# A change to a kernel

A Trainium2 kernel in raw Bass. Each change is traced through the code before it is run; then its result is given, and at the end why.

## The inputs

From the reference program:

~~~python
D_MODEL = 1024
BATCH = 1
SEQ = 256
DEPTH = 2
DEC_BATCH = 1
DEC_SEQ = 32
PAST_LEN = 256
CHUNK = 64
N_AB_LAYERS = (DEPTH + 1) // 2
N_RET_LAYERS = DEPTH // 2
EPS = 1e-6
GLA_HEADS = 4
GLA_DK = 64
GLA_DV = 128
GLA_QK = GLA_HEADS * GLA_DK
A_WIDTH = GLA_HEADS * GLA_DV
GLA_GATE_RANK = 16
GLA_TAU = 16.0
A_COLS = 2 * GLA_QK + A_WIDTH + GLA_GATE_RANK + A_WIDTH
A_SPLITS = [GLA_QK, 2 * GLA_QK, 2 * GLA_QK + A_WIDTH, 2 * GLA_QK + A_WIDTH + GLA_GATE_RANK]
RWKV_HEADS = 8
RWKV_N = 64
B_WIDTH = RWKV_HEADS * RWKV_N
RWKV_DECAY_LORA = 64
RWKV_A_LORA = 64
RWKV_GATE_LORA = 128
RWKV_GN_EPS = 64e-5
B_COLS = 3 * B_WIDTH + RWKV_DECAY_LORA + RWKV_A_LORA + RWKV_GATE_LORA
B_SPLITS = [B_WIDTH, 2 * B_WIDTH, 3 * B_WIDTH, 3 * B_WIDTH + RWKV_DECAY_LORA,
            3 * B_WIDTH + RWKV_DECAY_LORA + RWKV_A_LORA]
RET_HEADS = 4
RET_DK = D_MODEL // RET_HEADS
RET_DV = 2 * D_MODEL // RET_HEADS
RET_QK = RET_HEADS * RET_DK
RET_V = RET_HEADS * RET_DV
D_FF = 2816
~~~

The reference program's inputs, by name, type and shape:

~~~text
x_prompt: float32 [1, 256, 1024]
x_sample: float32 [1, 32, 1024]
state_gla: float32 [1, 1, 4, 64, 128]
state_rwkv: float32 [1, 1, 8, 64, 64]
state_shift: float32 [1, 1, 1, 1792]
state_ret: float32 [1, 1, 4, 256, 512]
norm_mix: float32 [2, 1024]
norm_ffn: float32 [2, 1024]
norm_final: float32 [1024]
ab_w_in: float32 [1, 1024, 3344]
ab_w_out: float32 [1, 1024, 1024]
gla_w_gate2: float32 [1, 16, 256]
gla_b_gate: float32 [1, 256]
gla_norm: float32 [1, 128]
rwkv_mu: float32 [1, 1792]
rwkv_w0: float32 [1, 512]
rwkv_w2: float32 [1, 64, 512]
rwkv_a0: float32 [1, 512]
rwkv_a2: float32 [1, 64, 512]
rwkv_g2: float32 [1, 128, 512]
rwkv_k_k: float32 [1, 512]
rwkv_k_a: float32 [1, 512]
rwkv_r_k: float32 [1, 8, 64]
rwkv_gn_g: float32 [1, 512]
rwkv_gn_b: float32 [1, 512]
ret_w_in: float32 [1, 1024, 6144]
ret_gn_g: float32 [1, 2048]
ret_gn_b: float32 [1, 2048]
ret_w_out: float32 [1, 2048, 1024]
ffn_w1: float32 [1, 1024, 2816]
ffn_w3: float32 [1, 1024, 2816]
ffn_w2: float32 [1, 2816, 1024]
moe_router: float32 [1, 1024, 8]
moe_w1: float32 [1, 8, 1024, 2816]
moe_w3: float32 [1, 8, 1024, 2816]
moe_w2: float32 [1, 8, 2816, 1024]
~~~

## The kernel

This version passes the check below. Parts that the changes do not touch are left out, as marked.

~~~python
from contextlib import ExitStack
import numpy as np
import concourse.bass as bass
from concourse import mybir
from concourse.alu_op_type import AluOpType as ALU
ACT = mybir.ActivationFunctionType
F32 = mybir.dt.float32
I32 = mybir.dt.int32
AX_X = mybir.AxisListType.X
P = 128
D, KD = 1024, 8
TP, TS = 256, 32
# ... lines 13 to 15 left out
GROUPS = [(0, 128), (128, 128), (256, 32)]
DFF = 2816
KF = DFF // P
NEXP = 8
QA, KA, VA, GA, OGA = 0, 256, 512, 1024, 1040
B0 = 1552
RB, KB, VB, LORA = B0, B0 + 512, B0 + 1024, B0 + 1536
RING = 3
RINGX = 6
CAP = 88
TILES = 96
MAX_ROUNDS = -(-T // CAP)
ZEROED = 16 * (6 + 1 + NEXP * MAX_ROUNDS)
EPS = 1e-6
SMALL_LOADS = 8
def const_layout():
    at, n = {}, 0
    for name, w in (("ident", 128), ("ones", 128), ("heads", 128), ("incl_t", 256), ("strict_incl_t", 256),
                    ("strict", 128), ("scan", T), ("chunk", 4), ("ident64", 64), ("cos", T), ("sin", T),
                    ("ret_mask", 4 * 256), ("ret_k", 3 * 4), ("ret_q", 4 * 32), ("cols", 128), ("before", 128)):
# ... lines 36 to 70 left out
    put("cols", np.tile(np.arange(P)[None], (P, 1)))
# ... lines 72 to 84 left out
class Tally:
    def __init__(self, sem, name=""):
        self.sem, self.name, self.base, self.k, self.i, self.per = sem, name, 0, 0, None, 0
    def enter(self, i, per):
        self.base, self.k, self.i, self.per = self.base + self.k, 0, i, per
# ... lines 90 to 97 left out
    def made(self, ins, n=1):
        ins.then_inc(self.sem, n)
        self.k += n
        return ins
    def wait(self, eng, d=0):
        eng.wait_ge(self.sem, self.value(d))
    def next(self, eng, n=1):
        self.k += n
        eng.wait_ge(self.sem, self.value())
    def link(self, eng, ins):
# ... lines 108 to 114 stand in the diff
    rw_plain rw_state_put rw_tok rw_bkx rw_scores rw_scored rw_q rw_squared rw_power rw_grown rw_grow rw_evac
    rw_akv rw_x rw_gh rw_ghs rw_bonus rw_mn rw_z rw_yi rw_mns rw_state rw_step rw_zs rw_ys rw_final rw_y
    rw_mean rw_root shifts_turned mixed abo_added ffn_silu ffn_made ffn_added ret_osb ret_mean ret_osq ret_var
    ret_evac ret_root ret_vturned ret_rotated ret_kturned ret_scores ret_vtok ret_ktok ret_states ret_att
    ret_state_in ret_o ret_stated_p ret_stated_s reto_added ret_done logits frames_turned picked placed
# ... lines 120 to 126 stand in the diff
RW_PER = dict(unit_used=3, rw_evac=3, rw_ksq=1, rw_ksum=1, rw_state_in=1, rw_state_turned=1, rw_feats=1, rw_turned=3,
              rw_plain=1, rw_state_put=1, rw_tok=3, rw_bkx=3, rw_scores=3, rw_scored=3, rw_q=1, rw_squared=12, rw_power=12,
              rw_grow=12, rw_grown=12, rw_akv=1, rw_x=1, rw_gh=1, rw_ghs=1, rw_mn=3, rw_z=1, rw_yi=1, rw_mns=3, rw_step=8,
              rw_state=9, rw_zs=1, rw_ys=1, rw_final=1, rw_y=1, rw_mean=1, rw_ysq=1, rw_var=1, rw_bonus=1, rw_kroot=1,
              rw_yis=1, rw_out=1, rw_centred=1, rw_root=1, dve_chain=17)
FFN_PER = dict(unit_used=6, first_block=6, ffn_made=6, ffn_silu=6)
DOWN_PER = dict(unit_used=3)
# ... lines 134 to 140 stand in the diff
def program(nc, a, o):
    with ExitStack() as ctx:
        layer0 = ExitStack()
        def sb(name, shape, where=ctx, dt=F32):
            return where.enter_context(nc.sbuf_tensor(name, shape, dt))
        ps = ctx.enter_context(nc.psum_tensor("ps", [P, 8, 512], F32))
        sem = {}
        for name in SEMAPHORES.split():
            sem[name] = ctx.enter_context(nc.semaphore(name))
        x_arrived = [ctx.enter_context(nc.semaphore(f"expert_weights_arrived_{s}")) for s in range(RINGX)]
        arrived = [ctx.enter_context(nc.semaphore(f"weights_arrived_{s}")) for s in range(RING)]
        ring = sb("ring", [P, RING, KD * 256])
        const = sb("const", [P, const_layout()[1]])
        rows = sb("rows", [P, 2, P])
# ... lines 155 to 161 left out
        def K(name, lo=0, n=None):
            at, w = const_layout()[0][name]
            return const[:, at + lo:at + (w if n is None else lo + n)]
# ... lines 165 to 231 left out
        R = ExitStack()
# ... lines 233 to 247 left out
        X = ExitStack()
        xring = sb("xring", [P, RINGX, 3 * D], X)
        htok = sb("htok", [P, 3, D], X)
        top = sb("top", [P, 3, 8], X)
        topi = sb("topi", [P, 3, 8], X, mybir.dt.uint32)
        topf = sb("topf", [P, 3, 8], X)
        prob = sb("prob", [P, 3, NEXP], X)
        pick = sb("pick", [P, 3, NEXP + 1], X)
        gate = sb("gate", [P, 3, NEXP], X)
        place = sb("place", [P, 3, NEXP + 1], X)
        small = sb("small", [P, 16], X)
        counts = sb("counts", [P, NEXP], X)
        rounds = sb("rounds", [1, 2], X, I32)
# ... lines 261 to 272 stand in the diff
        final_row = hT[0:1, :, :].rearrange("p k t -> p (k t)")[:, 0:D]
        final_w = yT[:, :, :].rearrange("p k t -> p (k t)")[:, 0:D]
        giveT = hT[0:CAP, KD - 1, :]
        yq = yT[0:TILES, :, :].rearrange("p k t -> p (k t)")[:, D:D + 512]
        FINAL_BANKS = (4, 1, 6)
# ... lines 278 to 283 stand in the diff
        W_OUT = a["ab_w_out"][0].rearrange("(k p) n -> p k n", p=P)
        W1, W3, W2, W_RET, W_RETO = (a[n][0].rearrange("(k p) n -> p k n", p=P) for n in ("ffn_w1", "ffn_w3", "ffn_w2", "ret_w_in", "ret_w_out"))
        X1, X3, X2 = (a[n][0].rearrange("e (k p) n -> e p k n", p=P) for n in ("moe_w1", "moe_w3", "moe_w2"))
        def norm_columns(r):
            return [V("norm_mix", 0, 8), V("norm_ffn", 0, 8), V("norm_mix", 8, 8), V("norm_ffn", 8, 8)][r]
        def count_rounds(eng):
            return eng.value_load(rounds[0:1, 0:1], min_val=1, max_val=MAX_ROUNDS)
        block = ctx.enter_context(nc.Block())
        @block.sync
        def _(sp):
            used = Tally(sem["unit_used"], "unit_used")
            unit = [0, None, 0]
            def load(parts):
                sent, i, per = unit
                if sent >= RING or i is not None:
                    need = max(sent - RING + 1, 1)
                    sp.wait_ge(sem["unit_used"], need if i is None else i * per + need)
                slot = sent % RING
                for n, (dst, src) in enumerate(parts):
                    sp.dma_start(dst(slot), src).then_inc(arrived[slot], 16)
# ... lines 304 to 306 left out
            sp.dma_start(const[:, 0:256], a["const"][:, 0:256]).then_inc(sem["in_ones"], 16)
            for g in range(2):
                sp.dma_start(xrow[:, g, :], a["x_prompt"][0, g * P:(g + 1) * P, :]).then_inc(sem["in_x"], 16)
            sp.dma_start(xrow[0:TS, 2, :], a["x_sample"][0]).then_inc(sem["in_x"], 16)
            for n, (name, _w) in enumerate(ROWS):
# ... lines 312 to 317 left out
                sp.dma_start(rows[at % P:at % P + w, at // P, :], src.rearrange("(j p) -> j p", p=P)).then_inc(sem["in_rows"], 16)
# ... lines 319 to 368 left out
            sp.wait_ge(sem["slot_free"], RINGX)
            sp.wait_ge(sem["ret_stored"], 32 * 4)
            def half_weights(e, turn, h, parts):
                for q in parts:
                    slot = q % RINGX
                    if (h, q) != (0, 8):
                        sp.wait_ge(sem["slot_free"], turn * TAKEN + (12 * h + q + (2 if (h, q) == (0, 7) else 1)))
                    if q < 8:
                        dst = xring[:, slot, 0:2 * HALF * P].rearrange("p (k n) -> p k n", k=2)
                        src = (X3 if q >= 4 else X1)[bass.ds(e, 1), :, q % 4 * 2:q % 4 * 2 + 2, HALF * P * h:HALF * P * (h + 1)][0]
                    else:
                        k0 = 3 * (q - 8)
                        n = min(3, HALF - k0)
                        dst = xring[:, slot, 0:n * D].rearrange("p (k n) -> p k n", k=n)
# ... lines 383 to 389 stand in the diff
                half_weights(e, turn, 0, range(6, 12))
                half_weights(e, turn, 1, range(12))
                half_weights(sp.snap((turn + 1) % NEXP), turn + 1, 0, range(6))
            half_weights(NEXP - 1, last, 0, range(6, 12))
            half_weights(NEXP - 1, last, 1, range(12))
        @block.tensor
        def _(pe):
            t = {n: Tally(s, n) for n, s in sem.items()}
            unit = [0, None, 0]
            def take():
                k, i, per = unit
                v = 16 * (k // RING + 1)
                pe.wait_ge(arrived[k % RING], v if i is None else i * (16 * per // RING) + v)
                unit[0] += 1
                return k % RING
# ... lines 405 to 411 left out
            def enter(i, per, units):
                for n, p in per.items():
                    t[n].enter(i, p)
                unit[1:] = [i, units]
# ... lines 416 to 424 left out
                    ins = nc.tensor.matmul(ps[:, 7, 0:T], K("ones"), yT[:, k, :], start=k == 0, stop=k == KD - 1)
                t["square_sums"].made(ins)
            pe.wait_ge(sem["in_ones"], 16)
            pe.wait_ge(sem["in_x"], 48)
            for k in range(KD):
                if k >= 4:
                    pe.wait_ge(sem["x_copied"], k - 3)
                for g, (g0, n) in enumerate(GROUPS):
                    ins = nc.tensor.transpose(ps[:, 2 + k % 4, g0:g0 + n], xrow[0:n, g, k * P:(k + 1) * P], K("ident")[0:n, 0:n])
                t["x_turned"].made(ins)
            pe.wait_ge(sem["in_rows"], 16 * len(ROWS))
            nc.tensor.transpose(ps[:, 0, 0:91], rows[0:91, 0, :], K("ident")[0:91, 0:91])
# ... lines 437 to 460 left out
            t["lora_out"].wait(pe)
# ... lines 462 to 464 left out
            with pe.Fori(0, 2) as i:
                enter(i, GLA_PER, 6)
                for b in range(4):
                    if b >= 2:
                        t["gla_evac"].wait(pe, b - 1)
# ... lines 470 to 477 left out
                t["gla_evac"].wait(pe)
                for g, (g0, n) in enumerate(GROUPS):
                    for j, src in enumerate((gf[:, 3, g0:g0 + n], gx[:, 2, g0:g0 + n], gx[:, 3, g0:g0 + n])):
                        ins = nc.tensor.transpose(ps[0:n, 4 + g, j * P:(j + 1) * P], src, K("ident"))
# ... lines 482 to 505 left out
                nc.tensor.matmul(ps[:, 3, 0:T], K("ones"), go[:, 0, :], start=True, stop=True)
# ... lines 507 to 533 left out
                        ins = nc.tensor.transpose(ps[0:n, 5 + g, j * P:(j + 1) * P], src[:, g0:g0 + n], K("ident"))
# ... lines 535 to 649 left out
                    ins = nc.tensor.transpose(ps[:, 2 + s2, 0:P], rst[:, slot, :], K("ident"))
# ... lines 651 to 728 left out
                    ins = nc.tensor.matmul(ps[:, 7, 0:T], K("ones"), ro[:, j, :], start=j == 0, stop=j == 3)
# ... lines 730 to 733 left out
                    ins = nc.tensor.matmul(ps[:, 6, 0:T], K("ones"), rosq[:, j, :], start=j == 0, stop=j == 3)
                t["ret_var"].made(ins)
            def head(first):
                for b in range(12):
                    if b >= 2:
                        t["ret_evac"].wait(pe, b - 1)
# ... lines 740 to 746 left out
                    if b == 8:
                        t["ret_evac"].wait(pe, 8)
# ... lines 749 to 752 left out
                                ins = nc.tensor.transpose(ps[0:n, 4 + g, j * P:(j + 1) * P], rvf[:, j, g0:g0 + n], K("ident"))
# ... lines 754 to 757 left out
                                ins = nc.tensor.transpose(ps[0:n, 2 + g // 2, (2 * (g % 2) + j) * P:(2 * (g % 2) + j + 1) * P], rrot[:, 2 + j, g0:g0 + n], K("ident"))
# ... lines 759 to 792 left out
            for half in range(2):
                for kh in range(2):
                    for j in (2 * half, 2 * half + 1):
# ... lines 796 to 804 left out
                        if j == 1 and kh == 0:
                            ret_var()
                            t["ret_done"].wait(pe, 1)
            pe.wait_ge(sem["reto_added"], 8)
            norm()
            for g, (g0, n) in enumerate(GROUPS):
                for k in range(KD):
                    if g == 0:
                        t["normed"].next(pe)
                    ins = nc.tensor.matmul(ps[0:n, 0, 8 * g:8 * g + 8], hT[:, k, g0:g0 + n], w_router[:, k, :], start=k == 0, stop=k == KD - 1)
                if g == 0:
                    t["slot_free"].made(ins, RINGX)
            t["logits"].made(ins)
            for g, (g0, n) in enumerate(GROUPS):
                for k in range(KD):
                    ins = nc.tensor.transpose(ps[0:n, 1 + 2 * g + k // 4, (k % 4) * P:(k % 4 + 1) * P], hT[:, k, g0:g0 + n], K("ident"))
            t["frames_turned"].made(ins)
# ... lines 822 to 829 stand in the diff
            t["frames_tok"].next(pe)
            for g, (g0, n) in enumerate(GROUPS):
                for k in range(KD):
                    ins = nc.tensor.transpose(ps[0:n, 1 + 2 * g + k // 4, (k % 4) * P:(k % 4 + 1) * P], xT[:, k, g0:g0 + n], K("ident"))
            t["x_turned"].made(ins)
            pe.wait_ge(sem["final_dmas"], 16)
            pe.wait_ge(sem["x_copied"], KD + 1)
# ... lines 837 to 863 stand in the diff
                        for c in range(nb):
                            for x in range(2):
                                k = q % 4 * 2 + x
# ... lines 867 to 875 stand in the diff
                for k in range(0, HALF, 2):
                    pair = range(k, min(k + 2, HALF))
                    if k in (0, 4, 8):
# ... lines 879 to 919 stand in the diff
                    ins = nc.tensor.matmul(ps[0:n, FINAL_BANKS[g] + c, :], giveT[:, g0:g0 + n], yx[:, 512 * c:512 * c + 512], start=True, stop=True)
                t["x_out"].made(ins)
        @block.scalar
        def _(act):
            t = {n: Tally(s, n) for n, s in sem.items()}
            A = nc.scalar.activation
            def enter(i, per):
                for n, p in per.items():
                    t[n].enter(i, p)
# ... lines 929 to 951 left out
            act.wait_ge(sem["x_copied"], KD)
# ... lines 953 to 990 left out
            with act.Fori(0, 2) as i:
# ... lines 992 to 1005 left out
                t["gla_evac"].wait(act)
# ... lines 1007 to 1133 left out
            act.wait_ge(sem["ret_stored"], 32 * 4)
# ... lines 1135 to 1140 left out
            for g, (g0, n) in enumerate(GROUPS):
                ins = A(htok[0:n, g, :], ps[0:n, 1 + 2 * g:3 + 2 * g, :].rearrange("p a n -> p (a n)"), ACT.Copy)
            t["frames_tok"].made(ins)
            t["x_turned"].next(act)
            for g, (g0, n) in enumerate(GROUPS):
                ins = A(xtok[0:n, g, :], ps[0:n, 1 + 2 * g:3 + 2 * g, :].rearrange("p a n -> p (a n)"), ACT.Copy)
                if g < 2:
                    ins.then_inc(sem["x_silu"], 1 + g)
# ... lines 1149 to 1186 stand in the diff
                act.dma_start(o[0][0, g0:g0 + n, :] if g < 2 else o[1][0], htok[0:n, g, :]).then_inc(sem["final_dmas"], 16)
            act.wait_ge(sem["final_dmas"], 16 * 4)
            act.wait_ge(sem["y_stored"], 16 * NEXP)
        @block.vector
        def _(dve):
            t = {n: Tally(s, n) for n, s in sem.items()}
            v = nc.vector
            def enter(i, per):
                for n, p in per.items():
                    t[n].enter(i, p)
# ... lines 1197 to 1199 left out
            def link(ins):
                t["dve_chain"].link(dve, ins)
            def tt(out, x, y, op=ALU.mult):
                return v.tensor_tensor(out, x, y, op)
            def stt(out, x, s, y, op0, op1):
                return v.scalar_tensor_tensor(out=out, in0=x, scalar=s, in1=y, op0=op0, op1=op1)
# ... lines 1206 to 1237 left out
            t["gate_out"].wait(dve)
# ... lines 1239 to 1343 left out
            def rw_masks(p):
# ... lines 1345 to 1353 left out
                t["rw_scored"].wait(dve)
# ... lines 1355 to 1360 left out
            def rw_finish(p):
                t["rw_root"].next(dve)
                t["rw_centred"].wait(dve)
# ... lines 1364 to 1369 left out
            def pair(p, more):
                t["rw_q"].wait(dve)
                for level in range(1, 5):
# ... lines 1373 to 1376 left out
                    t["rw_grown"].wait(dve)
# ... lines 1378 to 1395 left out
                t["rw_mns"].wait(dve)
# ... lines 1397 to 1429 left out
            for b in range(8):
                t["unit_used" if b % 2 else "first_block"].k += 1
                dve.wait_ge(sem["first_block"], 2 + b // 2)
                if b % 2:
                    dve.wait_ge(sem["unit_used"], 1 + 12 + 12 + b // 2 + 1)
# ... lines 1435 to 1460 left out
            def ret_norm(h):
# ... lines 1462 to 1466 left out
                t["ret_centred"].wait(dve)
# ... lines 1468 to 1515 left out
            for half in range(2):
                t["unit_used"].next(dve, 2)
                for b in range(4 * half, 4 * half + 4):
                    if b % 2 == 0:
                        t["unit_used"].next(dve, 1)
                    t["reto_added"].made(tt(xT[:, b, :], ps[:, b % 4, 0:T], xT[:, b, :], ALU.add))
# ... lines 1522 to 1531 stand in the diff
            for g, (g0, n) in enumerate(GROUPS):
                ins = v.tensor_scalar(prob[0:n, g, :], ps[0:n, 0, 8 * g:8 * g + 8], small[0:n, g:g + 1], None, ALU.subtract)
            t["logits_centred"].made(ins)
            t["logits_exp"].next(dve)
            for g, (g0, n) in enumerate(GROUPS):
                ins = v.tensor_reduce(small[0:n, 3 + g:4 + g], prob[0:n, g, :], AX_X, ALU.add)
# ... lines 1538 to 1554 left out
                v.tensor_scalar(pick[0:n, g, 0:NEXP], K("cols", 0, 8)[0:n], topf[0:n, g, 0:1], None, ALU.is_equal)
                ins = v.tensor_scalar(gate[0:n, g, :], K("cols", 0, 8)[0:n], topf[0:n, g, 1:2], None, ALU.is_equal)
            link(ins)
            for g, (g0, n) in enumerate(GROUPS):
                ins = tt(pick[0:n, g, 0:NEXP], pick[0:n, g, 0:NEXP], gate[0:n, g, :], ALU.add)
                tt(small[0:n, 9 + g:10 + g], top[0:n, g, 0:1], top[0:n, g, 1:2], ALU.add)
            t["picked"].made(v.memset(epsb[:, 4:5], 0.0))
            t["picked"].wait(dve)
            for g, (g0, n) in enumerate(GROUPS):
                ins = v.reciprocal(small[0:n, 12 + g:13 + g], small[0:n, 9 + g:10 + g])
            link(ins)
# ... lines 1566 to 1644 stand in the diff
            pool.wait_ge(sem["gla_states"], 2)
            pool.wait_ge(sem["rw_out"], 4)
            pool.wait_ge(sem["shifts_out"], 1)
            for s2, (og, orw, osh) in enumerate(((o[2], o[3], o[4]), (o[6], o[7], o[8]))):
                pool.dma_start(og[0, 0].rearrange("(q h) k v -> (h k) q v", q=2), gla_out[:, :, s2, :]).then_inc(sem["stored"], 16)
                pool.dma_start(orw[0, 0].rearrange("(q h) v k -> (h v) q k", q=4), rw_out[:, :, s2, :]).then_inc(sem["stored"], 16)
                pool.dma_start(osh[0, 0].rearrange("a (j p) -> (a j) p", p=P), shifto[14 * s2:14 * s2 + 14, :]).then_inc(sem["stored"], 16)
            pool.wait_ge(sem["abo_added"], 1)
            nc.gpsimd.memset(yx[:, :], 0.0).then_inc(sem["y_summed"], 1)
            pool.wait_ge(sem["y_summed"], 1)
            with pool.Fori(0, 1 + NEXP * MAX_ROUNDS) as i:
                pool.dma_start(Y_ROWS[bass.ds(i, 1)][0], yx[:, :]).then_inc(sem["stored"], 16)
            pool.wait_ge(sem["stored"], ZEROED)
            pool.wait_ge(sem["normed"], 3 * KD)
            pool.dma_start(rS0[:, :, :], a["state_ret"][0, 0, 0].rearrange("(x k) v -> k x v", x=2)).then_inc(sem["ret_state_in"], 16)
            pool.sem_inc(sem["ret_buffer"], 1)
            def store(i):
                for s2, dst in enumerate((o[5], o[9])):
                    pool.dma_start(dst[0, 0, bass.ds(i, 1)][0].rearrange("(x k) v -> k x v", x=2), rS[:, s2, :, :]).then_inc(sem["ret_stored"], 16)
            with pool.Fori(0, 3) as i:
# ... lines 1665 to 1668 left out
                pool.dma_start(rS0[:, :, :], a["state_ret"][0, 0, bass.ds(i + 1, 1)][0].rearrange("(x k) v -> k x v", x=2)).then_inc(sem["ret_state_in"], 16)
                pool.wait_ge(sem["ret_stored"], i * 32 + 32)
                pool.sem_inc(sem["ret_buffer"], 1)
            pool.wait_ge(sem["ret_stated_p"], 4)
# ... lines 1673 to 1679 stand in the diff
            pool.sem_inc(sem["y_summed"], 1)
            pool.wait_ge(sem["y_summed"], 2)
# ... lines 1682 to 1688 stand in the diff
            pool.wait_ge(sem["y_summed"], 8)
            for g, (g0, n) in enumerate(GROUPS):
                nc.gpsimd.tensor_tensor(ygat[0:n, g, 0, :], ygat[0:n, g, 0, :], ygat[0:n, g, 1, :], ALU.add).then_inc(sem["y_summed"], 1)
            pool.wait_ge(sem["y_summed"], 11)
            for g, (g0, n) in enumerate(GROUPS):
                nc.gpsimd.tensor_tensor(xtok[0:n, g, :], xtok[0:n, g, :], ygat[0:n, g, 0, :], ALU.add).then_inc(sem["y_summed"], 1)
_OUTS = [(1, TP, D), (1, TS, D), (1, 1, 4, 64, 128), (1, 1, 8, 64, 64), (1, 1, 1, 1792), (1, 1, 4, 256, 512),
# ... lines 1696 to 1711 left out
~~~

## The check

Each version is built for the chip and then run in the instruction-level simulator with its race detector on. The run must end, and the outputs must be finite and agree with the reference within bounds. A version can fail by a data race, a semaphore race, a deadlock, NaN or inf, wrong values, a read of memory that it has not written, or a refusal by the build. The simulator fills memory that was never written with NaN and refuses most reads of bytes that still belong to an earlier tile.

## Change 1, to the kernel above

~~~diff
--- before.py
+++ after.py
@@ -108,7 +108,7 @@
         self.made(ins)
         eng.wait_ge(self.sem, self.value())
 SEMAPHORES = """
-    unit_used in_ones in_x in_rows slot_free ret_stored rounds_known normed squares square_sums x_copied
+    unit_used in_ones in_x in_rows slot_free ret_stored routes_known normed squares square_sums x_copied
     x_turned vec_turned first_block in_lora ga_block gate_in gate_blocks lora_in gate_out lora_out lora_mixed
     gla_evac gla_feats gla_scores gla_turned gla_vt gla_kx gla_updates gla_masked gla_states gla_o gla_osq
     gla_osum gla_read rw_ksq rw_ksum rw_ysq rw_var rw_out rw_state_in rw_state_turned rw_feats rw_turned
@@ -120,7 +120,7 @@
     frames_tok final_dmas final_weights x_taken x_out x_give x_h x_read x_y y_stored y_summed x_ready roots in_const
     eps_set lora_raw lora_shifted act_chain gate_log gate_sums gate_exps decay_sums decay_exps gla_root gla_og
     rw_kroot rw_yis rw_centred shifts_out ret_centred ret_buffer logits_centred logits_exp x_silu final_squares
-    final_out dve_chain places_moved stored x_shift
+    final_out dve_chain places_moved stored x_shift x_up x_kept x_rows
 """
 GLA_PER = dict(unit_used=6, gla_evac=6, gla_feats=1, gla_scores=1, gla_turned=3, gla_vt=3, gla_kx=3, gla_updates=3,
                gla_masked=1, gla_states=1, gla_o=1, gla_osq=1, gla_osum=1, gla_read=1, gla_og=1, gla_root=1, dve_chain=12)
@@ -134,7 +134,7 @@
 RET_PER = dict(unit_used=6, first_block=6, ret_done=1, ret_evac=12, ret_vturned=1, ret_rotated=1, ret_kturned=1, ret_scores=1,
                ret_vtok=1, ret_ktok=1, ret_att=1, ret_state_in=16, ret_o=1, ret_states=1, ret_stated_p=1, ret_stated_s=1, ret_osb=1, ret_mean=1,
                ret_osq=1, ret_var=1, ret_centred=1, ret_root=1, ret_buffer=1, dve_chain=5)
-X_PER = dict(x_give=1, x_taken=2, x_h=2, x_y=1, x_shift=1)
+GATHERED = 2
 HALF = KF // 2
 UNITS = [(0, 4), (4, 5), (9, 2)]
 TAKEN = 24
@@ -261,12 +261,13 @@
         take_f = sb("take_f", [P, 3, CAP], X)
         give_f = sb("give_f", [P, 3, CAP], X)
         hx = sb("hx", [P, KD, CAP], X)
+        hx_next = sb("hx_next", [P, NEXP - 1, KD, CAP], X)
         gx_ = sb("gx_", [P, HALF, TILES], X)
         xsil = sb("xsil", [P, 3, 5 * CAP], X)
         yx = sb("yx", [CAP, D], X)
         xtok = sb("xtok", [P, 3, D], X)
         seat = sb("seat", [P, 3, 2, NEXP], X)
-        line = sb("line", [P, 3, 4], X)
+        line = sb("line", [P, 3, 2, 4], X)
         row = sb("row", [P, 3, 2], X, I32)
         share = sb("share", [P, 3, 2], X)
         X.close()
@@ -278,6 +279,7 @@
         LENT = (6, 7, 3)
         UP_AT = (((0, 0), (1, 0), (2, 0)), ((4, 0), (5, 0), (2, 256)))
         ygat = ring[:, :, :].rearrange("p g (j n) -> p g j n", j=2)
+        xt = ring[:, :, :].rearrange("p g (j n) -> p (g j) n", j=2)
         y_rows = nc.dram_tensor("y_rows", ((1 + NEXP * MAX_ROUNDS) * CAP, D), F32, kind="Internal").ap()
         Y_ROWS = y_rows.rearrange("(b s) n -> b s n", s=CAP)
         W_IN = a["ab_w_in"][0].rearrange("(k p) n -> p k n", p=P)
@@ -383,7 +385,7 @@
                         src = X2[bass.ds(e, 1), :, HALF * h + k0:HALF * h + k0 + n, :][0]
                     sp.dma_start(dst, src).then_inc(x_arrived[slot], 16)
             half_weights(0, 0, 0, range(6))
-            sp.wait_ge(sem["rounds_known"], 1)
+            sp.wait_ge(sem["routes_known"], 2)
             last = sp.value_load(rounds[0:1, 1:2], min_val=NEXP - 1, max_val=MAX_ROUNDS * NEXP - 1)
             with sp.Fori(0, last) as turn:
                 e = sp.snap(turn % NEXP)
@@ -822,8 +824,8 @@
             t["picked"].next(pe)
             for g, (g0, n) in enumerate(GROUPS):
                 for g2 in range(g):
-                    nc.tensor.matmul(ps[0:n, 7, 8 * g:8 * g + 8], K("ones", 0, n), pick[:, g2, 0:NEXP], start=g2 == 0, stop=False)
-                nc.tensor.matmul(ps[0:n, 7, 8 * g:8 * g + 8], K("before", 0, n)[0:n], pick[0:n, g, 0:NEXP], start=g == 0, stop=True)
+                    nc.tensor.matmul(ps[:, 7, 8 * g:8 * g + 8], K("ones"), pick[:, g2, 0:NEXP], start=g2 == 0, stop=False)
+                nc.tensor.matmul(ps[:, 7, 8 * g:8 * g + 8], K("before", 0, P)[0:n], pick[0:n, g, 0:NEXP], start=g == 0, stop=True)
             for g, (g0, n) in enumerate(GROUPS):
                 ins = nc.tensor.matmul(ps[:, 7, 32:40], K("ones")[0:n], pick[0:n, g, 0:NEXP], start=g == 0, stop=g == 2)
             t["placed"].made(ins)
@@ -837,27 +839,27 @@
             for c in range(2):
                 ins = nc.tensor.matmul(ps[:, 1 + c, :], K("ones")[0:1], final_row[:, 512 * c:512 * c + 512], start=True, stop=True)
             t["final_weights"].made(ins)
-            pe.wait_ge(sem["rounds_known"], 1)
+            pe.wait_ge(sem["routes_known"], 2)
             pe.wait_ge(sem["x_copied"], KD + 2)
-            def gather():
+            def gather(r, e):
                 for k in range(KD):
                     for g in range(3):
-                        ins = nc.tensor.matmul(ps[:, k // 4, (k % 4) * CAP:(k % 4 + 1) * CAP], htok[:, g, k * P:(k + 1) * P], take_f[:, g, :], start=g == 0, stop=g == 2)
+                        ins = nc.tensor.matmul(ps[:, 2 * e + k // 4, (k % 4) * CAP:(k % 4 + 1) * CAP], htok[:, g, k * P:(k + 1) * P], take_f[:, g, :], start=g == 0, stop=g == 2)
                     if k % 4 == 3:
-                        t["x_taken"].made(ins)
-            def x_wait(turn, h, q):
-                pe.wait_ge(x_arrived[q % RINGX], turn * 64 + h * 32 + 16 * (q // RINGX + 1))
-            def half_up(turn, h):
-                half = turn * 2 + h
+                        ins.then_inc(sem["x_taken"], 1)
+            def turn_rows(e):
+                for k in range(KD):
+                    ins = nc.tensor.transpose(ps[:, 2 * (e % 4) + k // 4, (k % 4) * CAP:(k % 4 + 1) * CAP], xt[0:CAP, e - GATHERED, k * P:(k + 1) * P], K("ident", 0, CAP)[0:CAP])
+                    if k % 4 == 3:
+                        ins.then_inc(sem["x_taken"], 1)
+            def x_wait(half, q):
+                pe.wait_ge(x_arrived[q % RINGX], half * 32 + 16 * (q // RINGX + 1))
+            def half_up(half):
                 pe.wait_ge(sem["x_read"], half * 3 + 3)
                 for q in range(8):
-                    if q == 0:
-                        pe.wait_ge(sem["x_h"], turn * 2 + 1)
-                    x_wait(turn, h, q)
+                    x_wait(half, q)
                     w = xring[:, q % RINGX, 0:2 * HALF * P].rearrange("p (k n) -> p k n", k=2)
                     for u, (b0, nb) in enumerate(UNITS):
-                        if q == 0 and u == 1:
-                            pe.wait_ge(sem["x_h"], turn * 2 + 2)
                         if q == 4 and u == 2:
                             pe.wait_ge(sem["x_silu"], half * 3 + 6)
                         bank, c0 = UP_AT[q // 4][u]
@@ -867,9 +869,11 @@
                                 for m in (0, 64):
                                     ins = nc.tensor.matmul(ps[m:m + 64, bank, c0 + c * CAP:c0 + (c + 1) * CAP], w[:, x, (b0 + c) * P + m:(b0 + c) * P + m + 64], hx[:, k, :],
                                                            start=k + c == 0, stop=k == KD - 1, skip_group_check=True)
+                        if q == 7 and u < 2:
+                            ins.then_inc(sem["x_up"], 1)
                     ins.then_inc(sem["slot_free"], 1)
-            def half_down(turn, h):
-                half = turn * 2 + h
+            def half_down(half):
+                pe.wait_ge(sem["x_y"], half + 1)
                 def rows(k):
                     q = 8 + k // 3
                     return xring[:, q % RINGX, k % 3 * D:k % 3 * D + D]
@@ -879,41 +883,44 @@
                         pe.wait_ge(sem["x_read"], half * 3 + (4 + k // 4))
                     for r in pair:
                         if r % 3 == 0:
-                            x_wait(turn, h, 8 + r // 3)
+                            x_wait(half, 8 + r // 3)
                     if len(pair) == 2:
                         for g, (x, c) in enumerate(((0, 0), (0, 1), (1, 1))):
                             for m in range(0, TILES, 32):
-                                ins = nc.tensor.matmul(ps[m:m + 32, 6 + c, :], gx_[:, k + x, m:m + 32], rows(k + x)[:, 512 * c:512 * c + 512], start=False, stop=k == 8, skip_group_check=True)
-                            ins = nc.tensor.matmul(ps[TILES:P, LENT[g], :], gx_[:, k + 1, 32 * g:32 * g + 32], rows(k + 1)[:, 0:512], start=False, stop=k == 8, skip_group_check=True)
+                                ins = nc.tensor.matmul(ps[m:m + 32, 6 + c, :], gx_[:, k + x, m:m + 32], rows(k + x)[:, 512 * c:512 * c + 512], start=k == 0 and x == 0, stop=k == 8 and x == 1 and c == 1, skip_group_check=True)
+                            ins = nc.tensor.matmul(ps[TILES:P, LENT[g], :], gx_[:, k + 1, 32 * g:32 * g + 32], rows(k + 1)[:, 0:512], start=k == 0, stop=k == 8, skip_group_check=True)
                     else:
                         for c in range(2):
                             for m in range(0, TILES, 32):
                                 ins = nc.tensor.matmul(ps[m:m + 32, 6 + c, :], gx_[:, k, m:m + 32], rows(k)[:, 512 * c:512 * c + 512], start=False, stop=True, skip_group_check=True)
                     if any(r % 3 == 2 or r == HALF - 1 for r in pair):
                         ins.then_inc(sem["slot_free"], 1)
-            t["x_give"].next(pe)
-            gather()
             n_rounds = count_rounds(pe)
             with pe.Fori(0, n_rounds) as r:
-                with nc.Fori(0, NEXP, engines=[mybir.EngineType.PE], hint_back_edge=True) as e:
-                    turn = r * NEXP + e
-                    enter(turn, X_PER, 0)
-                    t["x_y"].next(pe)
-                    for bank in LENT:
-                        nc.tensor.matmul(ps[:, bank, 0:1], K("ident"), K("before", 0, 1), start=True, stop=True, skip_group_check=True)
-                    with nc.Fori(0, 2, engines=[mybir.EngineType.PE], hint_back_edge=True) as h:
-                        half_up(turn, h)
-                        half_down(turn, h)
-                    t["x_give"].next(pe)
-                    gather()
-            for name in X_PER:
-                t[name].k = 0
-            enter(n_rounds * NEXP, X_PER, 33)
-            t["x_h"].next(pe, 2)
+                pe.wait_ge(sem["x_y"], r * 16 + 1)
+                pe.wait_ge(sem["x_read"], r * 48 + 3)
+                for e in range(GATHERED):
+                    pe.wait_ge(sem["x_give"], r * GATHERED + (e + 1))
+                    gather(r, e)
+                for e in range(GATHERED, NEXP):
+                    if e == GATHERED:
+                        pe.wait_ge(sem["x_rows"], r * (16 * (NEXP - GATHERED)) + 16 * (NEXP - GATHERED))
+                    if e >= 4:
+                        pe.wait_ge(sem["x_h"], r * (3 * NEXP) + (e - 3))
+                        pe.wait_ge(sem["x_kept"], r * NEXP + (e - 3))
+                    turn_rows(e)
+                pe.wait_ge(sem["x_kept"], r * NEXP + NEXP)
+                with nc.Fori(0, 2 * NEXP, engines=[mybir.EngineType.PE], hint_back_edge=True) as h:
+                    half = pe.snap(r * (2 * NEXP) + h)
+                    pe.wait_ge(sem["x_h"], r * (3 * NEXP) + h + NEXP)
+                    half_up(half)
+                    half_down(half)
+            pe.wait_ge(sem["x_silu"], n_rounds * 48 + 2)
+            pe.wait_ge(sem["x_read"], n_rounds * 48 + 3)
             for g, (g0, n) in enumerate(GROUPS):
                 ins = nc.tensor.matmul(ps[0:CAP, 0, g0:g0 + n], give_f[:, g, :], K("ident", 0, n), start=True, stop=True)
             t["x_turned"].made(ins)
-            t["x_y"].next(pe)
+            pe.wait_ge(sem["x_y"], n_rounds * 16 + 1)
             pe.wait_ge(sem["x_copied"], KD + 3)
             for g, (g0, n) in enumerate(GROUPS):
                 for c in range(2):
@@ -1149,38 +1156,43 @@
             t["x_copied"].made(ins)
             t["final_weights"].next(act)
             t["x_copied"].made(A(final_w, ps[:, 1:3, :].rearrange("p a n -> p (a n)"), ACT.Copy))
-            act.wait_ge(sem["rounds_known"], 1)
-            def keep_frames():
-                for x in range(2):
-                    t["x_taken"].next(act)
-                    t["x_h"].made(A(hx[:, 4 * x:4 * x + 4, :], ps[:, x, 0:4 * CAP].rearrange("p (k n) -> p k n", k=4), ACT.Copy))
-            keep_frames()
+            act.wait_ge(sem["routes_known"], 2)
+            act.wait_ge(sem["stored"], ZEROED + 16 * 6)
             with act.Fori(0, count_rounds(act)) as r:
+                for e in range(GATHERED, NEXP):
+                    act.dma_start(xt[0:CAP, e - GATHERED, :], Y_ROWS[bass.ds(r * NEXP + (e + 1), 1)][0]).then_inc(sem["x_rows"], 16)
+                for e in range(NEXP):
+                    act.wait_ge(sem["x_taken"], r * 16 + (2 * e + 2))
+                    A((hx_next[:, e - 1] if e else hx)[:, 4:8, :], ps[:, 2 * (e % 4) + 1, 0:4 * CAP].rearrange("p (k n) -> p k n", k=4), ACT.Copy).then_inc(sem["x_h"], 1)
                 with act.Fori(0, NEXP) as e:
                     turn = r * NEXP + e
-                    enter(turn, X_PER)
-                    t["x_y"].next(act)
+                    act.wait_ge(sem["x_y"], turn * 2 + 1)
                     act.dma_start(Y_ROWS[bass.ds(turn, 1)][0], yx[:, :]).then_inc(sem["y_stored"], 16)
                     for h in range(2):
                         act.wait_ge(sem["slot_free"], turn * TAKEN + (RINGX + 12 * h + 4))
                         act.wait_ge(sem["x_read"], turn * 6 + (3 * h + 3))
                         for u, (c0, nb) in enumerate(UNITS):
                             A(xsil[:, u, 0:nb * CAP], ps[:, UP_AT[0][u][0], 0:nb * CAP], ACT.Silu).then_inc(sem["x_silu"], 1)
-                    act.wait_ge(sem["y_stored"], turn * 16 + 16)
-                    act.wait_ge(sem["stored"], ZEROED)
-                    act.wait_ge(sem["slot_free"], turn * TAKEN + (RINGX + TAKEN))
-                    A(yx[:, 512:D], ps[0:CAP, 7, :], ACT.Copy)
-                    for g in range(3):
-                        ins = A(yq[32 * g:32 * g + 32, :], ps[TILES:P, LENT[g], :], ACT.Copy)
-                    t["x_shift"].made(ins)
-                    keep_frames()
+                        if h == 0:
+                            act.sem_inc(sem["x_h"], 1)
+                            act.wait_ge(sem["y_stored"], turn * 16 + 16)
+                        else:
+                            act.wait_ge(sem["slot_free"], turn * TAKEN + (RINGX + 12 * h + 8))
+                            A(hx[:, :, :], hx_next[:, bass.ds(e % (NEXP - 1), 1)][:, 0], ACT.Copy).then_inc(sem["x_h"], 1)
+                        act.wait_ge(sem["slot_free"], turn * TAKEN + (RINGX + 12 * h + 12))
+                        if h == 0:
+                            A(yx[:, 512:D], ps[0:CAP, 7, :], ACT.Copy)
+                        else:
+                            act.wait_ge(sem["x_y"], turn * 2 + 2)
+                        for g in range(3):
+                            ins = A(yq[32 * g:32 * g + 32, :], ps[TILES:P, LENT[g], :], ACT.Copy)
+                        ins.then_inc(sem["x_shift"], 1)
             t["x_turned"].next(act)
             t["x_copied"].made(A(giveT[:, :], ps[0:CAP, 0, 0:T], ACT.Copy))
             for g, (g0, n) in enumerate(GROUPS):
                 t["x_ready"].next(act)
                 t["final_squares"].made(A(xtok[0:n, g, :], htok[0:n, g, :], ACT.Square, accum_out=small[0:n, g:g + 1]))
-            for g, (g0, n) in enumerate(GROUPS):
-                t["final_squares"].wait(act, g - 2)
+                t["final_squares"].wait(act)
                 t["roots"].made(A(small[0:n, 3 + g:4 + g], small[0:n, g:g + 1], ACT.Sqrt, bias=eps(EPS)[0:n], scale=1.0 / D))
             for g, (g0, n) in enumerate(GROUPS):
                 t["final_out"].next(act)
@@ -1522,10 +1534,12 @@
             t["x_ready"].made(v.memset(epsb[:, 4:5], 0.0))
             dve.wait_ge(sem["ret_stored"], 32 * 4)
             norm(3)
-            t["logits"].next(dve)
             v.memset(htok[:, 2, :], 0.0)
             v.memset(take_f[:, 2, :], 0.0)
             v.memset(give_f[:, 2, :], 0.0)
+            v.memset(topf[:, 2, :], 0.0)
+            v.memset(gx_[:, :, CAP:TILES], 0.0).then_inc(sem["x_read"], 3)
+            t["logits"].next(dve)
             for g, (g0, n) in enumerate(GROUPS):
                 ins = v.tensor_reduce(small[0:n, g:g + 1], ps[0:n, 0, 8 * g:8 * g + 8], AX_X, ALU.max)
             link(ins)
@@ -1566,79 +1580,81 @@
             for g, (g0, n) in enumerate(GROUPS):
                 ins = stt(gate[0:n, g, :], prob[0:n, g, :], small[0:n, 12 + g:13 + g], pick[0:n, g, 0:NEXP], ALU.mult, ALU.mult)
             link(ins)
+            tt(seat[:, :, :, :], K("cols", 0, NEXP).unsqueeze(1).unsqueeze(1).to_broadcast([P, 3, 2, NEXP]), topf[:, :, 0:2].unsqueeze(3).to_broadcast([P, 3, 2, NEXP]), ALU.is_equal)
+            link(v.tensor_scalar(line[:, :, :, 2], topf[:, :, 0:2], float(CAP), float(CAP), ALU.mult, ALU.add))
             t["placed"].next(dve)
+            link(tt(seat[:, :, :, :], seat[:, :, :, :], ps[:, 7, 0:24].rearrange("p (g e) -> p g e", g=3).unsqueeze(2).to_broadcast([P, 3, 2, NEXP])))
+            link(v.tensor_reduce(line[:, :, :, 0], seat[:, :, :, :], AX_X, ALU.add))
+            link(v.tensor_scalar(line[:, :, :, 1], line[:, :, :, 0], CAP - 0.5, None, ALU.is_gt))
+            for x in range(2, MAX_ROUNDS):
+                link(stt(line[:, :, :, 1], line[:, :, :, 0], x * CAP - 0.5, line[:, :, :, 1], ALU.is_gt, ALU.add))
+            tt(line[:, :, :, 2], line[:, :, :, 2], line[:, :, :, 0], ALU.add)
+            link(v.tensor_scalar(line[:, :, :, 3], line[:, :, :, 1], 7.0 * CAP, None, ALU.mult))
+            t["routes_known"].made(tt(row[:, :, :], line[:, :, :, 2], line[:, :, :, 3], ALU.add))
             for g, (g0, n) in enumerate(GROUPS):
                 v.tensor_copy(place[0:n, g, 0:NEXP], ps[0:n, 7, 8 * g:8 * g + 8])
-                v.tensor_scalar(place[0:n, g, NEXP:NEXP + 1], ps[0:n, 7, 8 * g:8 * g + 1], float(CAP), None, ALU.subtract)
-                v.tensor_copy(pick[0:n, g, NEXP:NEXP + 1], pick[0:n, g, 0:1])
             link(v.tensor_reduce(small[:, 0:1], ps[:, 7, 32:40], AX_X, ALU.max))
             link(v.tensor_scalar(small[:, 1:2], small[:, 0:1], float(CAP), 1.0, ALU.is_gt, ALU.add))
             for x in range(2, MAX_ROUNDS):
                 link(stt(small[:, x:x + 1], small[:, 0:1], float(x * CAP), small[:, x - 1:x], ALU.is_gt, ALU.add))
             link(v.tensor_scalar(small[:, MAX_ROUNDS:MAX_ROUNDS + 1], small[:, MAX_ROUNDS - 1:MAX_ROUNDS], float(NEXP), -1.0, ALU.mult, ALU.add))
-            t["rounds_known"].made(v.tensor_copy(rounds[0:1, 0:2], small[0:1, MAX_ROUNDS - 1:MAX_ROUNDS + 1]))
-            t["rounds_known"].wait(dve)
-            def take(e):
-                for g, (g0, n) in enumerate(GROUPS):
-                    ins = v.tensor_scalar(take_f[0:n, g, :], K("cols", 0, CAP)[0:n], place[0:n, g, bass.ds(e, 1)], pick[0:n, g, bass.ds(e, 1)], ALU.is_equal, ALU.mult)
-                return ins
-            t["x_give"].made(take(0))
-            t["x_taken"].k += 2
+            t["routes_known"].made(v.tensor_copy(rounds[0:1, 0:2], small[0:1, MAX_ROUNDS - 1:MAX_ROUNDS + 1]))
+            t["routes_known"].wait(dve)
             for g, (g0, n) in enumerate(GROUPS):
                 for j in range(2):
                     v.tensor_scalar(share[0:n, g, j:j + 1], top[0:n, g, j:j + 1], small[0:n, 12 + g:13 + g], None, ALU.mult)
-                    ins = stt(seat[0:n, g, j, :], K("cols", 0, NEXP)[0:n], topf[0:n, g, j:j + 1], place[0:n, g, 0:NEXP], ALU.is_equal, ALU.mult)
-            link(ins)
-            for g, (g0, n) in enumerate(GROUPS):
-                ins = v.tensor_reduce(line[0:n, g, 0:2], seat[0:n, g, :, :], AX_X, ALU.add)
-            link(ins)
-            for g, (g0, n) in enumerate(GROUPS):
-                ins = stt(line[0:n, g, 2:4], topf[0:n, g, 0:2], float(CAP), line[0:n, g, 0:2], ALU.mult, ALU.add)
-                for x in range(1, MAX_ROUNDS):
-                    ins = v.tensor_scalar(seat[0:n, g, :, x], line[0:n, g, 0:2], x * CAP - 0.5, 7.0 * CAP, ALU.is_gt, ALU.mult)
-            link(ins)
-            for x in range(1, MAX_ROUNDS):
-                for g, (g0, n) in enumerate(GROUPS):
-                    ins = tt(line[0:n, g, 2:4], line[0:n, g, 2:4], seat[0:n, g, :, x], ALU.add)
-                link(ins)
-            for g, (g0, n) in enumerate(GROUPS):
-                ins = v.tensor_scalar(row[0:n, g, :], line[0:n, g, 2:4], float(CAP), None, ALU.add)
-            v.memset(gx_[:, :, CAP:TILES], 0.0).then_inc(sem["x_read"], 3)
             t["x_y"].made(v.memset(yx[:, :], 0.0))
             n_rounds = count_rounds(dve)
             with dve.Fori(0, n_rounds) as r:
+                for e in range(NEXP):
+                    if e < GATHERED:
+                        if e:
+                            dve.wait_ge(sem["x_taken"], r * 16 + 2 * e)
+                        for g, (g0, n) in enumerate(GROUPS):
+                            ins = v.tensor_scalar(take_f[0:n, g, :], K("cols", 0, CAP)[0:n], place[0:n, g, e:e + 1], pick[0:n, g, e:e + 1], ALU.is_equal, ALU.mult)
+                        ins.then_inc(sem["x_give"], 1)
+                    dve.wait_ge(sem["x_taken"], r * 16 + (2 * e + 1))
+                    v.tensor_copy((hx_next[:, e - 1] if e else hx)[:, 0:4, :], ps[:, 2 * (e % 4), 0:4 * CAP].rearrange("p (k n) -> p k n", k=4)).then_inc(sem["x_kept"], 1)
                 with dve.Fori(0, NEXP) as e:
                     turn = r * NEXP + e
-                    enter(turn, X_PER)
-                    t["x_taken"].wait(dve)
                     for g, (g0, n) in enumerate(GROUPS):
                         v.tensor_scalar(give_f[0:n, g, :], K("cols", 0, CAP)[0:n], place[0:n, g, bass.ds(e, 1)], gate[0:n, g, bass.ds(e, 1)], ALU.is_equal, ALU.mult)
-                    t["x_give"].made(take(e + 1))
                     for h in range(2):
-                        dve.wait_ge(sem["slot_free"], turn * TAKEN + (RINGX + 12 * h + 8))
                         for u, (c0, nb) in enumerate(UNITS):
-                            dve.wait_ge(sem["x_silu"], turn * 6 + (3 * h + u + 4))
+                            if u < 2:
+                                dve.wait_ge(sem["x_up"], turn * 4 + (2 * h + u + 1))
+                            else:
+                                dve.wait_ge(sem["slot_free"], turn * TAKEN + (RINGX + 12 * h + 8))
+                            dve.wait_ge(sem["x_silu"], turn * 6 + (3 * h + u + 3))
                             bank, at = UP_AT[1][u]
                             tt(gx_[:, c0:c0 + nb, 0:CAP], xsil[:, u, 0:nb * CAP].rearrange("p (c n) -> p c n", c=nb),
                                ps[:, bank, at:at + nb * CAP].rearrange("p (c n) -> p c n", c=nb)).then_inc(sem["x_read"], 1)
-                    t["x_shift"].next(dve)
-                    dve.wait_ge(sem["y_stored"], turn * 16 + 16)
-                    t["x_y"].made(tt(yx[:, 0:512], ps[0:CAP, 6, :], yq[0:CAP, :], ALU.add))
+                        if h == 0:
+                            dve.wait_ge(sem["y_stored"], turn * 16 + 16)
+                            dve.wait_ge(sem["x_shift"], turn * 2 + 1)
+                            tt(yx[:, 0:512], ps[0:CAP, 6, :], yq[0:CAP, :], ALU.add).then_inc(sem["x_y"], 1)
+                        else:
+                            dve.wait_ge(sem["slot_free"], turn * TAKEN + (RINGX + TAKEN))
+                            tt(yx[:, 0:512], ps[0:CAP, 6, :], yx[:, 0:512], ALU.add)
+                            tt(yx[:, 512:D], ps[0:CAP, 7, :], yx[:, 512:D], ALU.add)
+                            dve.wait_ge(sem["x_shift"], turn * 2 + 2)
+                            tt(yx[:, 0:512], yx[:, 0:512], yq[0:CAP, :], ALU.add).then_inc(sem["x_y"], 1)
                 for g, (g0, n) in enumerate(GROUPS):
                     ins = v.tensor_scalar(place[0:n, g, :], place[0:n, g, :], float(CAP), None, ALU.subtract)
                 ins.then_inc(sem["places_moved"], 1)
                 dve.wait_ge(sem["places_moved"], r + 1)
-            for name in X_PER:
-                t[name].k = 0
-            enter(n_rounds * NEXP, X_PER)
             dve.wait_ge(sem["y_summed"], 14)
-            for g, (g0, n) in enumerate(GROUPS):
-                t["x_out"].next(dve)
-                t["x_ready"].made(tt(htok[0:n, g, :], ps[0:n, FINAL_BANKS[g]:FINAL_BANKS[g] + 2, :].rearrange("p a n -> p (a n)"), xtok[0:n, g, :], ALU.add))
-            for g, (g0, n) in enumerate(GROUPS):
+            def finish(g, g0, n):
                 t["roots"].next(dve)
                 link(v.reciprocal(small[0:n, 6 + g:7 + g], small[0:n, 3 + g:4 + g]))
                 t["final_out"].made(stt(htok[0:n, g, :], htok[0:n, g, :], small[0:n, 6 + g:7 + g], final_w[0:n], ALU.mult, ALU.mult))
+            for g, (g0, n) in enumerate(GROUPS):
+                t["x_out"].next(dve)
+                t["x_ready"].made(tt(htok[0:n, g, :], ps[0:n, FINAL_BANKS[g]:FINAL_BANKS[g] + 2, :].rearrange("p a n -> p (a n)"), xtok[0:n, g, :], ALU.add))
+                if g == 1:
+                    finish(0, *GROUPS[0])
+            finish(1, *GROUPS[1])
+            finish(2, *GROUPS[2])
         @block.gpsimd
         def _(pool):
             pool.wait_ge(sem["gla_read"], 2)
@@ -1673,7 +1689,12 @@
             pool.wait_ge(sem["ret_stated_s"], 4)
             store(3)
             pool.wait_ge(sem["ret_stored"], 32 * 4)
-            pool.wait_ge(sem["rounds_known"], 1)
+            pool.wait_ge(sem["frames_tok"], 1)
+            pool.wait_ge(sem["routes_known"], 1)
+            for j in range(2):
+                for g, (g0, n) in enumerate(GROUPS):
+                    pool.indirect_dma_start(y_rows[:, :], bass.IndirectOffsetOnAxis(ap=row[0:n, g, j:j + 1], axis=0), htok[0:n, g, :], None).then_inc(sem["stored"], 16)
+            pool.wait_ge(sem["routes_known"], 2)
             pool.wait_ge(sem["x_y"], 1)
             n_rounds = count_rounds(pool)
             pool.wait_ge(sem["y_stored"], n_rounds * (16 * NEXP))
@@ -1682,7 +1703,7 @@
             for j in range(2):
                 for g, (g0, n) in enumerate(GROUPS):
                     pool.indirect_dma_start(ygat[0:n, g, j, :], None, y_rows[:, :], bass.IndirectOffsetOnAxis(ap=row[0:n, g, j:j + 1], axis=0)).then_inc(sem["stored"], 16)
-            pool.wait_ge(sem["stored"], ZEROED + 16 * 6)
+            pool.wait_ge(sem["stored"], ZEROED + 16 * 12)
             for j in range(2):
                 for g, (g0, n) in enumerate(GROUPS):
                     nc.gpsimd.tensor_scalar(ygat[0:n, g, j, :], ygat[0:n, g, j, :], share[0:n, g, j:j + 1], None, ALU.mult).then_inc(sem["y_summed"], 1)
~~~

### Trace

1. The diff, hunk by hunk.
 - Semaphores: `rounds_known` becomes `routes_known`; `x_up x_kept x_rows` are new. `X_PER` goes and `GATHERED = 2` comes.
 - Buffers: `hx_next` [P,7,8,88] is new; `line` becomes [P,3,2,4]; `xt` views `ring` as six 1024-wide rows.
 - SP: waits `routes_known` 2.
 - PE: placement on all 128 partitions; `gather` for experts 0 and 1; `turn_rows` transposes for 2 to 7; one loop over 16 halves; new start flags in `half_down`.
 - ACT: loads `xt` from `Y_ROWS`, keeps frames, reads the LENT banks in each half.
 - DVE: memsets moved, row indices computed early, `yx` summed over two halves.
 - Pool: scatters `htok` into `y_rows` by `row`; the gather count becomes `ZEROED + 16 * 12`.

2. Space. `hx_next` adds 7*8*88*4 = 19,712 bytes per partition. Allocations in lines 165 to 231 are left out, so the total cannot be formed and no verdict rests on it.

3. Rows. `line[...,2]` is 88*e + 88 + place, `line[...,3]` is 616*round. For expert 3, place 90: round 1, 264+88+90+616 = 1058 = block 12, seat 2. Block r*8+e+1 = 12. The index agrees with the `xt` load `Y_ROWS[r*NEXP+(e+1)]`. `topf[:,2]` is zeroed for unused partitions, and placement now fills all 128 partitions, so `seat` and `line` read written bytes.

4. Does the scatter race with the zeroing or the stores? Pool passes `stored >= ZEROED` (16*39 = 624) earlier, and `frames_tok` and `routes_known` before the scatter. ACT waits `ZEROED + 16 * 6` before it reads or stores blocks. Seats are distinct per expert, so the six scatters name distinct rows. These orders hold.

5. PSUM at the start of a round. Experts use banks 2*(e%4) and the next: e=0 has 0,1; e=3 has 6,7; e=4 returns to 0,1 after `x_h >= 1` and `x_kept >= 1`; e=7 returns to 6,7 after 4 of each. ACT copies the odd bank, DVE the even one. `take_f` is rewritten for e=1 after `x_taken >= 2`. `xt` is reloaded in round 1 only after ACT has passed `x_taken` 16. Closed.

6. Counts in the half loop. `x_h` gains 8 + 16 = 24 per round. PE half 0 asks 8, half 1 asks 9 (ACT's `sem_inc` after the silus), half 2 asks 10 (the `hx` copy, after slot_free reaches RINGX+20), half 15 asks 23. The copy at e=7 takes index 7%7 = 0 and is unused. No cycle appears: PE half 1 needs `x_y >= 2` only at `half_down`, DVE supplies it from half 0.

7. Is `x_silu` now waited one too low? The start contributes 1+2 = 3, so DVE's first wait of 0+3 passes before any silu. Yet DVE first waits `x_up`, set at q=7, and PE has by then passed `x_silu >= half*3+6` at q=4, meaning all three silus. For u=2 the slot_free wait is later still. The order reaches DVE through PE, so this closes.

8. `half_down` flags. At k=0, x=0 starts banks 6 and 7 in quadrants 0 to 2; LENT starts quadrant 3 of banks 6, 7, 3. The Trainium skill's PSUM page states that the clear is per bank and written quadrant, so these do not clear each other. ACT's LENT reads at partitions 96 to 127 beside DVE's reads at 0 to 87 are in different quadrants, which that page allows.

9. DVE in half 1 of turn 0 issues:
 `tt(yx[:, 0:512], ps[0:CAP, 6, :], yx[:, 0:512], ALU.add)`
 `tt(yx[:, 512:D], ps[0:CAP, 7, :], yx[:, 512:D], ALU.add)`
 `dve.wait_ge(sem["x_shift"], turn * 2 + 2)`
 `tt(yx[:, 0:512], yx[:, 0:512], yq[0:CAP, :], ALU.add).then_inc(sem["x_y"], 1)`
 The first and last share `yx[:, 0:512]`. Does anything order the read after the write? The first two carry no increment. `x_shift` comes from ACT's LENT copies, gated by slot_free and by `x_y >= 2`, which DVE raised in half 0. None follows the first add. The Trainium skill's VectorE page says the drain does not make a same-engine read-after-write safe without a semaphore; it reports one intervening op as removing the stale read in measurement. Here there is one, so silicon may be right, but no semaphore orders the accesses. Elsewhere this kernel puts `link` even where two ops stand between producer and consumer, as in the three-group loop of `v.reciprocal` followed by `link(ins)`. The read is unordered on every turn.

10. Does half 1's first add have the same trouble with half 0's write? That write raises `x_y` to 2, PE waits it before `half_down` and raises slot_free, and DVE waits RINGX+24. Ordered.

11. Last block. ACT stores turn t-1's output to block t at turn t, so blocks 0 to 8n-1 are stored. Block 8n, the output of the last turn, is never stored; it is supplied by `giveT` and `yx`. Formerly block 8n held zeros. Now the scatter has put `htok` rows of expert 7's last round there, and nothing zeroes them. The gather reads them, scales by `share` and adds them to `xtok`, on top of the `giveT` product. With n=1 every token of expert 7 gets an extra share*htok: finite and wrong. With n=2 it vanishes only if expert 7 holds at most 88 tokens.

12. Weighing. Two faults stand: the unordered read of `yx[:, 0:512]`, present in turn 0 whatever the data, and the stale inputs in block 8n, which show only at the final comparison and depend on the routing. The race is met first if the detector treats a Vector read-after-write without a semaphore as unordered, as the kernel's own links suggest. The forecast is a data race, with wrong values as the next likeliest.

Verdict before the run: it fails with a data race (chance of passing: 10 in 100).

### Result

The version failed with a data race.

~~~text
RaceCondition: Single-core race (core 0)
READ(yx) without proper synchronization with prior op WRITE(yx) which is DVE instruction #763, but this READ is only synchronized with DVE instructions through #762.
Prior Instruction I-6210 : DVE TensorTensor wait:S[slot_free]>=R[DVE_tmp_6207] out=[dt.float32@yx_set:[[1024, 88], [1, 512]]] in=[dt.float32@ps_set+3072:[[4096, 88], [1, 512]], dt.float32@yx_set:[[1024, 88], [1, 512]]] op=AluOpType.add 
Current Instruction I-6215 : DVE TensorTensor wait:S[x_shift]>=R[DVE_tmp_6212] out=[dt.float32@yx_set:[[1024, 88], [1, 512]]] in=[dt.float32@yx_set:[[1024, 88], [1, 512]], dt.float32@yT_set+1024:[[2304, 88], [1, 512]]] op=AluOpType.add  update:S[x_y]++1
~~~

## Trying a fix

Step 9 found the race: READ(yx) is the DVE add of `yq` (I-6215), and WRITE(yx) is DVE #763 (I-6210); synchronization reaches only #762. The repair gives #763 its own increment and wait. Step 11's block 8n is cleared before the gather, and the `place` update now leaves out column `NEXP`, whose printed writer the change removed.

~~~diff
--- before.py
+++ after.py
@@ -121,5 +121,5 @@
     eps_set lora_raw lora_shifted act_chain gate_log gate_sums gate_exps decay_sums decay_exps gla_root gla_og
     rw_kroot rw_yis rw_centred shifts_out ret_centred ret_buffer logits_centred logits_exp x_silu final_squares
-    final_out dve_chain places_moved stored x_shift x_up x_kept x_rows
+    final_out dve_chain places_moved stored x_shift x_up x_kept x_rows y_halved
 """
 GLA_PER = dict(unit_used=6, gla_evac=6, gla_feats=1, gla_scores=1, gla_turned=3, gla_vt=3, gla_kx=3, gla_updates=3,
@@ -1636,10 +1636,11 @@
                         else:
                             dve.wait_ge(sem["slot_free"], turn * TAKEN + (RINGX + TAKEN))
-                            tt(yx[:, 0:512], ps[0:CAP, 6, :], yx[:, 0:512], ALU.add)
+                            tt(yx[:, 0:512], ps[0:CAP, 6, :], yx[:, 0:512], ALU.add).then_inc(sem["y_halved"], 1)
                             tt(yx[:, 512:D], ps[0:CAP, 7, :], yx[:, 512:D], ALU.add)
                             dve.wait_ge(sem["x_shift"], turn * 2 + 2)
+                            dve.wait_ge(sem["y_halved"], turn + 1)
                             tt(yx[:, 0:512], yx[:, 0:512], yq[0:CAP, :], ALU.add).then_inc(sem["x_y"], 1)
                 for g, (g0, n) in enumerate(GROUPS):
-                    ins = v.tensor_scalar(place[0:n, g, :], place[0:n, g, :], float(CAP), None, ALU.subtract)
+                    ins = v.tensor_scalar(place[0:n, g, 0:NEXP], place[0:n, g, 0:NEXP], float(CAP), None, ALU.subtract)
                 ins.then_inc(sem["places_moved"], 1)
                 dve.wait_ge(sem["places_moved"], r + 1)
@@ -1699,10 +1700,12 @@
             n_rounds = count_rounds(pool)
             pool.wait_ge(sem["y_stored"], n_rounds * (16 * NEXP))
-            pool.sem_inc(sem["y_summed"], 1)
+            nc.gpsimd.memset(ygat[0:CAP, 0, 0, :], 0.0).then_inc(sem["y_summed"], 1)
             pool.wait_ge(sem["y_summed"], 2)
+            pool.dma_start(Y_ROWS[bass.ds(n_rounds * NEXP, 1)][0], ygat[0:CAP, 0, 0, :]).then_inc(sem["stored"], 16)
+            pool.wait_ge(sem["stored"], ZEROED + 16 * 7)
             for j in range(2):
                 for g, (g0, n) in enumerate(GROUPS):
                     pool.indirect_dma_start(ygat[0:n, g, j, :], None, y_rows[:, :], bass.IndirectOffsetOnAxis(ap=row[0:n, g, j:j + 1], axis=0)).then_inc(sem["stored"], 16)
-            pool.wait_ge(sem["stored"], ZEROED + 16 * 12)
+            pool.wait_ge(sem["stored"], ZEROED + 16 * 13)
             for j in range(2):
                 for g, (g0, n) in enumerate(GROUPS):
~~~

`y_halved` reaches `turn + 1` exactly when half 1's first add of that turn ends, so the last add is ordered. The clearing of block 8n follows all ACT stores; seven DMAs then precede the gather's six, hence 13, and `y_summed` keeps its counts. The risks are one more semaphore, the register-held block offset on Pool, and orders around buffers whose lines are left out. A pass is more likely than not. Chance of passing: 74 in 100.

The patched version passed the check.

The patched version passes, so the race is gone and no further error is reported; it was not run on a chip. `y_halved` orders the two adds, a real cure. Clearing block 8n and narrowing the `place` update were not run alone, so no run shows that either is needed. The patch gives up no part of the change, but the gather now also waits for the clearing DMA.

## Why change 1 failed

The deciding rule comes from the message: a Vector read of what an earlier Vector instruction wrote needs, before the read, an explicit drain or a wait on a semaphore raised by that write or by work ordered after it. Before the change one add per turn wrote `yx[:, 0:512]` from PSUM and `yq`, so no such pair existed.

The Trainium skill's VectorE page lists one intervening Vector op as enough to remove the stale read, and the `yx[:, 512:D]` add stands there, so a chip would probably read the right bytes. No chip run is shown.

The trace in hindsight. The forecast was right. Step 9 decided it; the result settles the doubt, stated in step 12, about how the detector treats a Vector read after write.

Step 12's count, "Two faults stand", leaves out a third hazard that the printed lines suggest: the diff removes the write of `place[0:n, g, NEXP:NEXP + 1]`, yet the end of each round still subtracts over `place[0:n, g, :]`. No printed line writes that column before this update first reads it; whether a left-out line does is not shown. The patched version restricts the update to `0:NEXP`.

Step 11's arithmetic holds: block 8n keeps scattered `htok` rows that the gather reads. The patched version clears that block before the gather. Neither hazard was run by itself, since the race stopped the failing version first. Step 2 left the space open because of left-out lines; the passing run shows that `hx_next` fits.

To carry over. When one Vector operation is split into several that update the same SBUF columns in place, check that before the next read there is an explicit drain or a wait on a semaphore raised by the write or by work ordered after it: a wait on another engine's semaphore counts only if that engine's increment follows the write.
